# A change to a kernel

A Trainium2 kernel in Tile. Each change is traced through the code before it is run; then its result is given, and at the end why.

## The inputs

From the reference program:

~~~python
D_MODEL = 1024
BATCH = 1
SEQ = 256
DEPTH = 1
HEAD_DIM = 64
N_HEADS_TOTAL = D_MODEL // HEAD_DIM
N_HEADS_MOBA = N_HEADS_TOTAL // 2
N_HEADS_SWA = N_HEADS_TOTAL - N_HEADS_MOBA
N_KV_SWA = 2
GQA_GROUP = N_HEADS_SWA // N_KV_SWA
MIX_WIDTH = N_HEADS_TOTAL * HEAD_DIM
MOBA_BLOCK = 256
MOBA_TOPK = 3
MOBA_QCHUNK = 16
SWA_WINDOW = 128
N_BUCKETS = 32
MAX_DISTANCE = 128
D_FF = 4 * D_MODEL
EPS = 1e-6
W_A = N_HEADS_MOBA * HEAD_DIM
W_QB = N_HEADS_SWA * HEAD_DIM
W_KVB = N_KV_SWA * HEAD_DIM
D_IN = 3 * W_A + W_QB + 2 * W_KVB
MIX_WIDTH_2 = 256
CONV_K = 3
GMLP_GROUPS = 4
GMLP_CHUNK = 128
SB_HEADS = MIX_WIDTH_2 // HEAD_DIM
FOX_HEADS = MIX_WIDTH_2 // HEAD_DIM
Q_BLOCK = 128
N_BRANCH = 4
FFN_HIDDEN = -(-8 * D_MODEL // (3 * 256)) * 256
IN_SPLIT_SIZES = (MIX_WIDTH_2, MIX_WIDTH_2, MIX_WIDTH_2, 2 * MIX_WIDTH_2, MIX_WIDTH_2, MIX_WIDTH_2, MIX_WIDTH_2,
                  MIX_WIDTH_2, MIX_WIDTH_2, MIX_WIDTH_2, FOX_HEADS, N_BRANCH * D_MODEL)
def setup_inputs(seed=0):
    out = dict(first_inputs(seed))
    for name, value in second_inputs(seed + 1).items():
        if name != "x":
            out[name + "_2"] = value
    return out
def setup_inputs(seed=0):
    import zlib
    import numpy as np
    out = dict(_drawn_inputs(seed))
    spreads = {}
    factors = {'sinks': 6.327,
     'b1': 5.465,
     'b2': 8.0,
     'gmlp_ln_g_2': 6.344,
     'gmlp_ln_b_2': 26.21,
     'fox_q_norm_g_2': 8.0,
     'fox_k_norm_g_2': 8.0,
     'b_spatial_2': 3.483,
     'norm_ffn_g_2': 3.115}
    for name, (base, spread) in spreads.items():
        noise = np.random.default_rng([zlib.crc32(name.encode()), seed]).standard_normal(out[name].shape)
        drawn = base * np.exp(spread * noise) if base else spread * noise
        out[name] = __import__('jax').numpy.asarray(drawn.astype(out[name].dtype))
    for name, factor in factors.items():
        out[name] = (out[name] * factor).astype(out[name].dtype)
    return out
~~~

## The kernel

This version passes the check below. Parts that the changes do not touch are left out, as marked.

~~~python
from contextlib import ExitStack
import concourse.bass as bass
import concourse.tile as tile
from concourse import mybir
from concourse._compat import with_exitstack
F32 = mybir.dt.float32
F32R = mybir.dt.float32r
AF = mybir.ActivationFunctionType
ALU = mybir.AluOpType
AX = mybir.AxisListType
PSUM = bass.MemoryType.PSUM
DRAM = bass.MemoryType.DRAM
EPS = 1e-6
D = 1024
S = 256
BIG = 1e30
FMAX = 3.0e38
C_BADA = 0
C_G0 = 48
C_G2 = 56
C_B1 = 64
C_CONV = 96
C_FQ = 102
C_FK = 103
NCOL = 104
R_G1 = 0
R_G3 = 1024
R_LNG = 2048
R_LNB = 2304
R_SINK = 2560
R_BF = 2568
# ... lines 32 to 34 left out
R_GM = 5644
R_GF = 6668
R_C = 7692
NROW = 8716
# ... lines 39 to 43 left out
):
# ... lines 45 to 47 left out
    def free(ap):
        n = 1
        for z in ap.shape[1:]:
            n *= z
        return n
    def key_of(ap):
        return getattr(ap, "tensor", ap).name, getattr(ap, "offset", 0) // 1024
    class Paced:
        def __init__(self, engine, name, fixed, each, delay):
            self.engine, self.name, self.fixed, self.each, self.delay = engine, name, fixed, each, delay
        def __getattr__(self, op):
            f = getattr(self.engine, op)
            def call(*args, **kw):
                aps = [(k, z) for k, z in list(enumerate(args)) + list(kw.items()) if hasattr(z, "shape")]
                outs = [z for k, z in aps if k in ("out", "accum_out") or k == 0]
                n = free(outs[0])
                if self.name == "T":
                    lhs = kw["lhsT"] if "lhsT" in kw else args[1]
                    cost = n * self.each * (1 if lhs.dtype == F32R else 4)
                else:
                    cost = self.fixed + self.each * n
                if op == "dma_start":
                    cost = 4.0
                    now["dma"] = max(now["dma"], now["T"], now["V"]) + n * outs[0].shape[0] * 4 / 350e3
                begin = now[self.name]
                for _, z in aps:
                    by, t = written.get(key_of(z), ("", 0.0))
                    if by != self.name:
                        begin = max(begin, t)
                end = begin + cost
                now[self.name] = begin + 1.1 if op == "dma_start" else end
                if op == "tensor_tensor_reduce":
                    outs.append(aps[-1][1])
                for z in outs:
                    written[key_of(z)] = self.name, end + self.delay
                return f(*args, **kw)
            return call
    P = nc.sync
    G = Paced(nc.gpsimd, "G", 0.4, 2 / 960, 0.1)
    V = Paced(nc.vector, "V", 0.06, 1 / 960, 0.13)
    A = Paced(nc.scalar, "A", 0.2, 1 / 1400, 0.13)
    T = Paced(nc.tensor, "T", 0.0, 1 / 2400, 0.15)
    NRAW, NW, NADA, NADA0, SLACK = 3, 4, 2, 5, 1.0
    ALLP = slice(None)
    const = ctx.enter_context(tc.tile_pool(name="const", bufs=1))
    rawp = ctx.enter_context(tc.tile_pool(name="rawp", bufs=NRAW))
    wp = ctx.enter_context(tc.tile_pool(name="wp", bufs=NW))
    xp = ctx.enter_context(tc.tile_pool(name="xp", bufs=1))
    hp = ctx.enter_context(tc.tile_pool(name="hp", bufs=2))
    rowp = ctx.enter_context(tc.tile_pool(name="rowp", bufs=2))
    npool = ctx.enter_context(tc.tile_pool(name="npool", bufs=3))
    fullp = ctx.enter_context(tc.tile_pool(name="fullp", bufs=2))
    adap = ctx.enter_context(tc.tile_pool(name="adap", bufs=NADA))
    sm = ctx.enter_context(tc.tile_pool(name="sm", bufs=16))
    mmp = ctx.enter_context(tc.tile_pool(name="mmp", bufs=2, space=PSUM))
    bp = ctx.enter_context(tc.tile_pool(name="bp", bufs=4, space=PSUM))
    dram = ctx.enter_context(tc.tile_pool(name="dram", bufs=1, space=DRAM))
    ctx.enter_context(tc.manual_schedule())
    def small(name, n):
        return sm.tile([128, n], F32, name=name, tag="sm")
    def n4(name, n=1024):
        return npool.tile([128, n], F32, name=name, tag="n4")
    def row4(name):
        return rowp.tile([128, D], F32, name=name, tag="row4")
    def mm_tile():
        return mmp.tile([128, 1024], F32, name="mm", tag="mm")
    def b_tile():
        return bp.tile([128, 512], F32, name="b", tag="b")
    def sub(pair, *ix):
        return tuple(z[ix] for z in pair)
    def flat(pair):
        return tuple(z.rearrange("p k n -> p (k n)") for z in pair)
    specs = []
    at = {}
    def plan(key, nk, nn, pieces, kind="w"):
        at[key] = len(specs)
        specs.append((key, nk, nn, pieces, kind))
    def plan_cols(key, w, pieces, nn):
        for g in range(2):
            plan(key + (g,), 4, nn, [(off, n, w[g * 512:(g + 1) * 512, c0:c0 + n]) for off, n, c0 in pieces])
    def plan_rows(key, w, g, kind="w"):
        plan(key + (g,), 2, D, [(0, D, w[g * 256:(g + 1) * 256, :])], kind)
    units = []
    unit_at = {}
    def plan_ada(vec, fts, at=None):
        for ft in fts:
            unit_at[vec, ft] = len(units)
            units.append((vec, ft, len(specs) if at is None else at))
    for kp in range(4):
        for vec in (1, 0):
            plan_ada(vec, (2 * kp, 2 * kp + 1))
        plan(("qk", kp), 2, D, [(0, D, w_in[kp * 256:(kp + 1) * 256, 0:D])], "parts")
        plan(("vk", kp), 2, 768, [(off, n, w_in[kp * 256:(kp + 1) * 256, c0:c0 + n])
                                  for off, n, c0 in ((0, 512, 1024), (512, 256, 2048))])
    NSTART = len(specs)
    for g in range(2):
        plan(("qb", g), 4, 512, [(0, 512, w_in[g * 512:(g + 1) * 512, 1536:2048])], "swap")
    for g in range(4):
        plan_rows(("wo",), w_out, g, "raw")
    for k, at_ in enumerate((3,3,4,5,6,6,99,99)):
        plan_ada((2, 4, 3, 5)[k // 2], range(k % 2 * 4, k % 2 * 4 + 4), NSTART + at_)
    for i in range(8):
        plan_cols(("w1", i), w1, [(0, 512, i * 512)], 512)
        if i:
            for g in range(2):
                plan_rows(("w2",), w2, (i - 1) * 2 + g)
    for g in range(2):
        plan_rows(("w2",), w2, 14 + g)
    plan_cols(("f1",), w_in_2, [(0, 512, 2048)], 512)
    plan_cols(("f2",), w_in_2, [(0, 260, 2560)], 260)
    plan_cols(("sqk",), w_in_2, [(0, 512, 1280)], 512)
    plan_cols(("cbc",), w_in_2, [(0, 512, 0)], 512)
    plan_cols(("cxu",), w_in_2, [(0, 512, 512)], 512)
    plan_cols(("svv",), w_in_2, [(0, 256, 1792), (256, 256, 1024)], 512)
    for b in range(4):
        for i in range(2):
            plan_cols(("gate", b, i), w_in_2, [(0, 512, 2820 + b * D + i * 512)], 512)
            if i == (0 if b == 3 else 1):
                plan_rows(("wb",), w_branch, b)
    for g in range(4):
        plan_rows(("wo2",), w_out_2, g)
    NH = 2816
    NB = 11
    for i in range(NB):
        plan_cols(("wg", i), w_ffn_in, [(0, 256, i * 256), (256, 256, NH + i * 256)], 512)
        if i:
            plan_rows(("wf",), w_ffn_out, i - 1)
    plan_rows(("wf",), w_ffn_out, NB - 1)
    raws, split, adas = {}, {}, {}
    state = {"dma": 0, "next": 0, "half": 0, "live": 0, "raws": 0, "ada_dma": 0, "ada_next": 0, "freed": 0.0}
    arrives, spare = {}, []
    def arrival(nbytes):
        now["dma"] = max(now["dma"], now["T"], now["V"]) + nbytes / 350e3
        return now["dma"] + 2.2
    def fetch_w():
        i = state["dma"]
        if i >= len(specs):
            return False
        key, nk, nn, pieces, kind = specs[i]
        if kind == "raw":
            odd = key[-1] % 2
            if state["next"] < i or (not odd and state["live"] >= NW):
                return False
            state["live"] += 1 - odd
            state["next"] = i + 1
            raw = wp.tile([128, 2048], F32, name="wfull", tag=("whi", "wlo")[odd])
        elif state["raws"] >= NRAW:
            return False
        else:
            state["raws"] += 1
            raw = rawp.tile([128, 2048], F32, name="raw", tag="raw")[:, :nk * nn]
        r3 = raw.rearrange("p (k n) -> p k n", k=nk)
        if kind == "parts":
            for k in range(nk):
                P.dma_start(r3[:, k, :], pieces[0][2][k * 128:k * 128 + 128, :])
            pieces = []
        for off, n, src in pieces:
            P.dma_start(r3[:, :, off:off + n], src.rearrange("(k p) n -> p k n", p=128))
        arrives[i] = arrival(512 * nk * nn)
        if kind == "raw":
            split[i] = r3
            written[key_of(raw)] = "dma", arrives[i]
        else:
            raws[i] = raw
            written[key_of(raw)] = "dma", arrives[i]
        state["dma"] += 1
        return True
    def fetch_ada():
        i = state["ada_dma"]
        if i >= len(units):
            return False
        vec, ft, _ = units[i]
        if i < 16:
            if i - state["ada_next"] >= NADA0:
                return False
            raw = raw0.tile([128, D], F32, name="ada")
        else:
            if i - max(16, state["ada_next"]) >= (2 * NADA if i < 40 else NADA):
                return False
            if i < 40 and i % 4 >= NADA:
                if i == 18:
                    spare.append(hp.tile([128, 2048], F32, name="spare", tag="hlo"))
                raw = spare[0][:, i % 2 * D:i % 2 * D + D]
            else:
                raw = adap.tile([128, D], F32, name="ada")
        c0 = vec * D + ft * 128
        P.dma_start(raw, w_ada[c0:c0 + 128, :])
        adas[i] = raw, arrival(512 * D)
        written[key_of(raw)] = "dma", adas[i][1]
        state["ada_dma"] += 1
        return True
    def fetch():
        while True:
            i, j = state["ada_dma"], state["dma"]
            if i < 16 or j < NSTART:
                if not (fetch_ada() if i < len(units) and units[i][2] <= j else fetch_w()):
                    return
            else:
                ada_first = i < len(units) and units[i][2] <= j
                if not (fetch_ada() if ada_first else fetch_w() or units[i:] and units[i][2] > NSTART + 50 and fetch_ada()):
                    return
    def split_half():
        i, h = state["next"], state["half"]
        key, nk, nn, pieces, kind = specs[i]
        raw = raws[i]
        if h == 0:
            state["live"] += 1
            split[i] = tuple(wp.tile([128, 2048], F32R, name=n, tag=n)[:, :nk * nn] for n in ("whi", "wlo"))
        hi, lo = split[i]
        n = nk * nn // 2
        if kind == "swap":
            r3 = raw.rearrange("p (k n) -> p k n", k=nk)
            for k in range(nk // 2 * h, nk // 2 * h + nk // 2):
                ri = r3[:, k, :].rearrange("p (e j d) -> p j e d", e=2, d=64)
                h4 = hi[:, k * nn:(k + 1) * nn].rearrange("p (j e d) -> p j e d", e=2, d=64)
                l4 = lo[:, k * nn:(k + 1) * nn].rearrange("p (j e d) -> p j e d", e=2, d=64)
                A.copy(h4, ri)
                V.tensor_sub(l4, ri, h4.bitcast(F32))
        else:
            sl = slice(h * n, h * n + n)
            A.copy(hi[:, sl], raw[:, sl])
            V.tensor_sub(lo[:, sl], raw[:, sl], hi[:, sl].bitcast(F32))
        state["half"] = 1 - h
        if h:
            del raws[i]
            state["raws"] -= 1
            state["next"] += 1
            split[i] = (hi.rearrange("p (k n) -> p k n", k=nk), lo.rearrange("p (k n) -> p k n", k=nk))
            fetch()
    def ada_unit():
        i = state["ada_next"]
        vec, ft, _ = units[i]
        raw, _ = adas.pop(i)
        V.tensor_tensor_reduce(raw, raw, cbc, 1.0, colt[:, C_BADA + vec * 8 + ft:C_BADA + vec * 8 + ft + 1], ALU.mult,
                               ALU.add, mod[:, vec * 8 + ft:vec * 8 + ft + 1])
        state["ada_next"] += 1
        fetch()
    def modulation(vec, ft):
        while state["ada_next"] <= unit_at[vec, ft]:
            ada_unit()
    def bg():
        while state["paced"] and max(now["V"], now["A"]) < now["T"] + SLACK:
            i, j = state["next"], state["ada_next"]
            ada = j in adas and adas[j][1] <= now["T"]
            spl = i in raws and (state["half"] or (
                arrives[i] <= now["T"]
                and (state["live"] < NW - 1 or state["live"] < NW and state["freed"] + 1.0 <= now["T"])))
            if spl and not (ada and state["half"] == 0 and state["turn"]):
                split_half()
                state["turn"] = True
            elif ada:
                ada_unit()
                state["turn"] = False
            else:
                return
    state["turn"] = state["paced"] = False
    def W(*key):
        i = at[key]
        fetch()
        while state["next"] <= i:
            if state["dma"] <= state["next"]:
                ada_unit()
            else:
                split_half()
        return split[i]
    def done(*key):
        i = at[key]
        del split[i]
        if specs[i][4] != "raw" or key[-1] % 2:
            state["live"] -= 1
            state["freed"] = now["T"]
            fetch()
    def mm3(o, l, r, start, stop):
        lh, ll = l
        rh, rl = r
        T.matmul(out=o, lhsT=lh, rhs=rh, start=start, stop=False, skip_group_check=True)
        T.matmul(out=o, lhsT=lh, rhs=rl, start=False, stop=False, skip_group_check=True)
        T.matmul(out=o, lhsT=ll, rhs=rh, start=False, stop=stop, skip_group_check=True)
        bg()
    def prodB(o, w, c0, h, kts, nkt, first):
        for i, kt in enumerate(kts):
            mm3(o, sub(w, ALLP, i, slice(c0, c0 + 128)), sub(h, ALLP, kt, ALLP),
                start=(first and kt == 0), stop=(kt == nkt - 1))
    def prodA(o, w, c0, n, h, t, kts, nkt):
        for i, kt in enumerate(kts):
            mm3(o, sub(h, ALLP, kt, slice(t * 128, t * 128 + 128)), sub(w, ALLP, i, slice(c0, c0 + n)),
                start=(kt == 0), stop=(kt == nkt - 1))
    def quantaB(box, key, h, banks):
        def q(g, j):
            if g == 0 and j == 0:
                box["o"] = banks()
            if j == 0:
                box["w"] = W(*key, g)
            prodB(box["o"][j], box["w"], j * 128, h, range(g * 4, g * 4 + 4), 8, j % 2 == 0)
            if j == 3:
                done(*key, g)
        return [lambda g=g, j=j: q(g, j) for g in range(2) for j in range(4)]
    def mm_banks(box):
        def f():
            box["ps"] = mm_tile()
            return [box["ps"][:, j * 256:(j + 1) * 256] for j in range(4)]
        return f
    def weave(main, side):
        n, m = len(main), len(side)
        k = 0
        for i, q in enumerate(main):
            while k < m and k * n <= i * m:
                side[k]()
                k += 1
                bg()
            q()
            bg()
        while k < m:
            side[k]()
            k += 1
            bg()
    ph1a = ExitStack()
    biasp = ph1a.enter_context(tc.tile_pool(name="biasp", bufs=1))
    bias = [biasp.tile([128, 8, 256], F32, name=f"bias{i}") for i in range(2)]
    ph0 = ExitStack()
    raw0 = ph0.enter_context(tc.tile_pool(name="raw0", bufs=NADA0))
    xt = [xp.tile([128, D], F32, name=f"x{t}") for t in range(2)]
    colt = const.tile([128, NCOL], F32, name="colt")
# ... lines 371 to 376 left out
    mhalf = const.tile([128, 16], F32, name="mhalf")
    G.memset(mhalf, -0.5)
    ident = const.tile([128, 128], F32, name="ident")
# ... lines 380 to 382 left out
    ones = const.tile([128, 128], F32, name="ones")
    G.memset(ones, 1.0)
    def rstd(ss, n, count, name, more=None):
        v = small(name + "v", n)
        V.tensor_scalar(v, ss, 1.0 / count, EPS if more is None else more, op0=ALU.mult, op1=ALU.add)
        r = small(name + "r", n)
        G.tensor_tensor(r, v, mhalf[:, :n], op=ALU.pow)
        return r
    fetch()
    mod = const.tile([128, 48], F32, name="mod")
# ... lines 393 to 399 left out
    A1 = const.tile([128, 8], F32, name="A1")
    A2 = const.tile([128, 8], F32, name="A2")
    B1, B2 = mod[:, 0:8], mod[:, 24:32]
    def scales(vec, f0, n, dst, gain):
        modulation(vec, f0 + n - 1)
        V.scalar_tensor_tensor(dst[:, f0:f0 + n], mod[:, vec * 8 + f0:vec * 8 + f0 + n], 1.0,
                               colt[:, gain + f0:gain + f0 + n], op0=ALU.add, op1=ALU.mult)
    diag = {}
    def gates_diag(vec, half):
        modulation(vec, half * 4 + 3)
        dg = diag[half] = n4("dg", 512)
        for j in range(4):
            c = vec * 8 + half * 4 + j
            V.tensor_scalar(dg[:, j * 128:j * 128 + 128], ident, mod[:, c:c + 1], None, op0=ALU.mult)
    def gates_row(half, g):
        b = b_tile()
        T.matmul(out=b, lhsT=ones, rhs=diag.pop(half), start=True, stop=True)
        sl = slice(half * 512, half * 512 + 512)
        V.tensor_mul(g[:, sl], b, g[:, sl])
    def normed_T(xd, t, b4):
        xs, dg = xd
        for ft in range(8):
            c0 = (ft % 2) * 256 + t * 128
            T.matmul(out=b4[ft // 2][:, c0:c0 + 128], lhsT=xs[:, ft * 128:(ft + 1) * 128], rhs=dg, start=True, stop=True,
                     skip_group_check=True)
    def split_t(h, t, b4, a=None, b=None):
        ts = slice(t * 128, t * 128 + 128)
        for i in range(4):
# ... lines 428 to 433 left out
            full = fullp.tile([128, 256], F32, name="full")
            srcs = [b4[i][:, f * 256 + t * 128:f * 256 + t * 128 + 128] for f in range(2)]
            for f in range(2):
                ft = 2 * i + f
                A.activation(out=h[0][:, ft, ts], in_=srcs[f], func=AF.Identity, scale=a[:, ft:ft + 1],
                             bias=b[:, ft:ft + 1])
            for f in range(2):
                ft = 2 * i + f
                V.tensor_scalar(full[:, f * 128:f * 128 + 128], srcs[f], a[:, ft:ft + 1], b[:, ft:ft + 1], op0=ALU.mult,
                                op1=ALU.add)
            hi, lo = sub(h, ALLP, slice(2 * i, 2 * i + 2), ts)
            V.tensor_sub(lo, full.rearrange("p (f n) -> p f n", f=2), hi.bitcast(F32))
    def h_pair():
        return tuple(hp.tile([128, 2048], F32R, name=n, tag=n).rearrange("p (k n) -> p k n", n=256)
                     for n in ("hhi", "hlo"))
    def resid(t, y, gain):
        if gain is None:
            for i in range(2):
                sl = slice(i * 512, i * 512 + 512)
                V.tensor_add(xt[t][:, sl], y[:, sl], xt[t][:, sl])
            return
        tmp = n4("tmp")
        ss = small("ssy", 1)
        A.activation(out=tmp, in_=y, func=AF.Square, accum_out=ss)
        r = rstd(ss, 1, D, "ry")
        for i in range(2):
            sl = slice(i * 512, i * 512 + 512)
            V.tensor_mul(tmp[:, sl], y[:, sl], gain[:, sl])
        for i in range(2):
            sl = slice(i * 512, i * 512 + 512)
            V.scalar_tensor_tensor(xt[t][:, sl], tmp[:, sl], r, xt[t][:, sl], op0=ALU.mult, op1=ALU.add)
    def normed(t, grow):
        xn = n4("xn")
        ss = small("ssx", 2)
        for i in range(2):
            sl = slice(i * 512, i * 512 + 512)
            A.activation(out=xn[:, sl], in_=xt[t][:, sl], func=AF.Square, accum_out=ss[:, i:i + 1])
        def times_gain(i):
            if grow is not None:
                sl = slice(i * 512, i * 512 + 512)
                V.tensor_mul(xn[:, sl], xt[t][:, sl], grow[:, sl])
        s1 = small("ssum", 1)
        V.tensor_scalar(s1, ss[:, 0:1], 1.0 / D, EPS, op0=ALU.mult, op1=ALU.add)
        times_gain(0)
        r = rstd(ss[:, 1:2], 1, D, "rx", s1)
        times_gain(1)
        dg = fullp.tile([128, 256], F32, name="dg", tag="full")[:, :128]
        V.tensor_scalar(dg, ident, r, None, op0=ALU.mult)
        return (xt[t] if grow is None else xn), dg
    xTt = hp.tile([128, 2048], F32, name="xT", tag="hhi")
    xT = [xTt[:, 0:1024], xTt[:, 1024:2048]]
    pst = [[b_tile(), b_tile(), b_tile(), b_tile()]]
    for t in range(2):
        normed_T(normed(t, None), t, pst[0])
    for i in range(2):
        for j in range(2):
            A.copy(xT[i][:, j * 512:(j + 1) * 512], pst[0][i * 2 + j])
    rowc = const.tile([128, 524], F32, name="rowc")
    nsink = const.tile([128, 8], F32, name="nsink")
    sinkc = rowc[:, 512:520]
    dline = dram.tile([16, 32, 384], F32, name="dline")
    bl = b_tile()
    def bias_lines():
        T.matmul(out=bl[0:16, 0:384], lhsT=lin[:, 768:784], rhs=lin[:, 0:384], start=True, stop=False)
        T.matmul(out=bl[0:16, 0:384], lhsT=ident[0:32, 0:16], rhs=lin[:, 384:768], start=False, stop=True)
    def bias_copies():
        A.copy(lin[0:16, 0:384], bl[0:16, 0:384])
        G.dma_start(dline, lin[0:16, 0:384].unsqueeze(1).to_broadcast([16, 32, 384]))
    def bias_tiles(h0):
        for a in range(4):
            src = bass.AP(tensor=dline.tensor, offset=dline.offset + h0 * 32 * 384 + 127 - 32 * a,
                          ap=[[383, 32], [32 * 384, 8], [1, 256]])
            P.dma_start(bias[h0 // 8][32 * a:32 * a + 32], src)
        written[key_of(bias[h0 // 8])] = "dma", arrival(1 << 20)
    def small_rows():
        G.dma_start(G1, rows[:, R_G1:R_G1 + D].to_broadcast([128, D]))
        G.dma_start(rowc, rows[:, R_LNG:R_LNG + 524].to_broadcast([128, 524]))
    h1 = h_pair()
    psq, psk = mm_tile(), mm_tile()
    psva = [b_tile(), b_tile()]
    pskv = b_tile()
    ph1 = ExitStack()
    for kp in range(4):
        scales(1, kp * 2, 2, A1, C_G0)
        modulation(0, kp * 2 + 1)
        if kp == 2:
            bias_copies()
        fulls = []
        for ft in (kp * 2, kp * 2 + 1):
            src = xT[ft // 4][:, (ft % 4) * 256:(ft % 4 + 1) * 256]
            fulls.append(fullp.tile([128, 256], F32, name="full"))
            A.activation(out=h1[0][:, ft, :], in_=src, func=AF.Identity, scale=A1[:, ft:ft + 1], bias=B1[:, ft:ft + 1])
            V.tensor_scalar(fulls[-1], src, A1[:, ft:ft + 1], B1[:, ft:ft + 1], op0=ALU.mult, op1=ALU.add)
        for ft in (kp * 2, kp * 2 + 1):
            V.tensor_sub(h1[1][:, ft, :], fulls[ft % 2], h1[0][:, ft, :].bitcast(F32))
        if kp == 3:
            bias_tiles(0)
        w = W("qk", kp)
        wv = W("vk", kp)
        if kp == 0:
            bias_lines()
        if kp == 3:
            ph0.close()
            p1 = ph1.enter_context(tc.tile_pool(name="p1", bufs=1))
            u4 = ph1.enter_context(tc.tile_pool(name="u4", bufs=3))
            ap_ = ph1.enter_context(tc.tile_pool(name="ap", bufs=3))
            def t4(name):
                return u4.tile([128, 1024], F32, name=name, tag="u4")
            qaT, kaT = t4("qaT"), t4("kaT")
            state["paced"] = True
        for ps, c in ((psq, 0), (psk, 512)):
            for k in range(2):
                for j in range(4):
                    mm3(ps[:, j * 256:(j + 1) * 256], sub(w, ALLP, k, slice(c + j * 128, c + j * 128 + 128)),
                        sub(h1, ALLP, kp * 2 + k, ALLP), start=(kp == 0 and k == 0 and j % 2 == 0), stop=(kp == 3 and k == 1))
            if kp == 3:
                if c == 0:
                    A.activation(out=qaT, in_=psq, func=AF.Copy, scale=0.125)
                else:
                    V.tensor_copy(kaT, psk)
        done("qk", kp)
        for k in range(2):
            for j in range(2):
                mm3(pskv[:, j * 256:(j + 1) * 256], sub(wv, ALLP, k, slice(512 + j * 128, 640 + j * 128)),
                    sub(h1, ALLP, kp * 2 + k, ALLP), start=(kp == 0 and k == 0 and j == 0), stop=(kp == 3 and k == 1))
        for t in range(2):
            for k in range(2):
                mm3(psva[t], sub(h1, ALLP, kp * 2 + k, slice(t * 128, t * 128 + 128)), sub(wv, ALLP, k, slice(0, 512)),
                    start=(kp == 0 and k == 0), stop=(kp == 3 and k == 1))
        done("vk", kp)
    vt = [p1.tile([128, 640], F32, name=f"v{t}") for t in range(2)]
    kbT = p1.tile([128, 256], F32, name="kbT")
    vbT = fullp.tile([128, 256], F32, name="vbT", tag="full")
    A.copy(kbT, pskv[:, 0:256])
    A.copy(vbT, pskv[:, 256:512])
    A.copy(vt[0][:, 0:512], psva[0])
    A.copy(vt[1][:, 0:512], psva[1])
    def turn_v():
        b = b_tile()
        for t in range(2):
            T.transpose(b[:, t * 128:t * 128 + 128], vbT[:, t * 128:t * 128 + 128], ident)
        for t in range(2):
            A.copy(vt[t][:, 512:640], b[:, t * 128:t * 128 + 128])
    class Soft:
        def __init__(self, q, k, v0, v1, bias, o, fin, init=FMAX, sink=None, extra=None, pool=None):
            self.__dict__.update(locals())
        def prepare(self):
            self.ex = self.extra() if self.extra else None
        def scores(self):
            q, k = self.q(), self.k()
            ex = self.ex
            s = self.s = b_tile()
            T.matmul(out=s[:, 0:256], lhsT=q[:, 128:256], rhs=k, start=True, stop=ex is None, skip_group_check=True)
            if ex is not None:
                lt, c = ex
                T.matmul(out=s[:, 0:128], lhsT=lt[:, 128:256], rhs=c[:, 128:256], start=False, stop=False,
                         skip_group_check=True)
                T.matmul(out=s[:, 0:256], lhsT=lt[:, 256:384], rhs=c, start=False, stop=True, skip_group_check=True)
            T.matmul(out=s[:, 256:384], lhsT=q[:, 0:128], rhs=k[:, 0:128], start=True, stop=ex is None,
                     skip_group_check=True)
            if ex is not None:
                T.matmul(out=s[:, 256:384], lhsT=lt[:, 0:128], rhs=c[:, 128:256], start=False, stop=True,
                         skip_group_check=True)
        def rows(self):
            s = self.s
            sb = self.sb = self.pool.tile([128, 384], F32, name="S", tag="S", bufs=2)
            nm = self.nm = small("nm", 2)
            V.tensor_tensor_reduce(sb[:, 0:256], s[:, 0:256], self.bias, -1.0, self.init, ALU.add, ALU.min, nm[:, 0:1])
            V.tensor_tensor_reduce(sb[:, 256:384], s[:, 256:384], self.bias[:, 128:256], -1.0, self.init, ALU.add,
                                   ALU.min, nm[:, 1:2])
        def act(self):
            sb, nm = self.sb, self.nm
            p = self.p = self.pool.tile([128, 384], F32, name="P", tag="P")
            den = self.den = small("den", 2)
            A.activation(out=p[:, 0:256], in_=sb[:, 0:256], func=AF.Exp, scale=-1.0, bias=nm[:, 0:1],
                         accum_out=den[:, 0:1])
            A.activation(out=p[:, 256:384], in_=sb[:, 256:384], func=AF.Exp, scale=-1.0, bias=nm[:, 1:2],
                         accum_out=den[:, 1:2])
            if self.sink is not None:
                self.es = small("es", 2)
                A.activation(out=self.es, in_=nm, func=AF.Exp, bias=self.sink)
        def norm(self):
            p, den = self.p, self.den
            if self.sink is not None:
                V.tensor_add(den, den, self.es)
            rd = small("rd", 2)
            V.reciprocal(rd, den)
            V.tensor_scalar(p[:, 0:256], p[:, 0:256], rd[:, 0:1], None, op0=ALU.mult)
            V.tensor_scalar(p[:, 256:384], p[:, 256:384], rd[:, 1:2], None, op0=ALU.mult)
        def turn(self):
            p = self.p
            pt = b_tile()
            T.transpose(pt[:, 0:128], p[:, 256:384], ident)
            T.transpose(pt[:, 128:256], p[:, 0:128], ident)
            T.transpose(pt[:, 256:384], p[:, 128:256], ident)
            self.pt = self.pool.tile([128, 384], F32, name="PT", tag="PT", bufs=2)
            A.copy(self.pt, pt[:, 0:384])
        def weigh(self):
            o = self.o()
            v0, v1 = self.v0(), self.v1()
            T.matmul(out=o[:, 0:256], lhsT=v0, rhs=self.pt[:, 0:256], start=True, stop=False, skip_group_check=True)
            T.matmul(out=o[:, 128:256], lhsT=v1, rhs=self.pt[:, 256:384], start=False, stop=True,
                     skip_group_check=True)
            if self.fin:
                self.fin()
    class Stick(Soft):
        def rows(self):
            s = self.s
            z = self.z = self.pool.tile([128, 384], F32, name="S", tag="S", bufs=2)
            V.tensor_add(z[:, 0:256], s[:, 0:256], self.bias)
            V.tensor_add(z[:, 256:384], s[:, 256:384], self.bias[:, 128:256])
        def act(self):
            self.p = self.pool.tile([128, 384], F32, name="P", tag="P")
            A.activation(out=self.p, in_=self.z, func=AF.Sigmoid)
            self.om = self.pool.tile([128, 384], F32, name="om", tag="om", bufs=2)
            A.activation(out=self.om, in_=self.z, func=AF.Sigmoid, scale=-1.0)
        def norm(self):
            be, om = self.p, self.om
            cp = self.pool.tile([128, 386], F32, name="cp", tag="cp", bufs=1)
            V.memset(cp[:, 256:257], 1.0)
            V.memset(cp[:, 385:386], 1.0)
            V.tensor_tensor_scan(cp[:, 255::-1], om[:, 255::-1], om[:, 255::-1], 1.0, ALU.mult, ALU.min)
            V.tensor_tensor_scan(cp[:, 384:256:-1], om[:, 383:255:-1], om[:, 383:255:-1], 1.0, ALU.mult, ALU.min)
            V.tensor_mul(be[:, 0:256], be[:, 0:256], cp[:, 1:257])
            V.tensor_mul(be[:, 256:384], be[:, 256:384], cp[:, 258:386])
    def steps(heads):
        n = len(heads)
        heads[0].prepare()
        def step(i):
            if i < n:
                heads[i].scores()
            if 0 <= i - 1 < n:
                heads[i - 1].act()
            if i < n:
                heads[i].rows()
            if 0 <= i - 1 < n:
                heads[i - 1].norm()
            if i + 1 < n:
                heads[i + 1].prepare()
            if 0 <= i - 2 < n:
                heads[i - 2].turn()
            if 0 <= i - 3 < n:
                heads[i - 3].weigh()
        return [lambda i=i: step(i) for i in range(n + 3)]
    def split_out(dst, ix, src):
        if not isinstance(dst, tuple):
            A.copy(dst[:, ix, :], src)
            return
        hi, lo = sub(dst, ALLP, ix, ALLP)
        A.copy(hi, src)
        V.tensor_sub(lo, src, hi.bitcast(F32))
    def pair_out(dst, ix):
        box = {}
        def o(e):
            if e == 0:
                box["o"] = b_tile()
            return box["o"][64 * e:64 * e + 64, :]
        return [(lambda: o(0), None), (lambda: o(1), lambda: split_out(dst, ix, box["o"][:, 0:256]))]
    at1 = hp.tile([128, 2048], F32, name="at1", tag="hhi").rearrange("p (k n) -> p k n", n=256)
    box = {}
    heads = []
    for j in range(8):
        outs = pair_out(at1, j)
        for e in range(2):
            h = 2 * j + e
            pr = slice(64 * e, 64 * e + 64)
            if j < 4:
                cs = slice(j * 256, j * 256 + 256)
                heads.append(Soft(lambda pr=pr, cs=cs: qaT[pr, cs], lambda pr=pr, cs=cs: kaT[pr, cs],
                                  lambda h=h: vt[0][:, h * 64:h * 64 + 64], lambda h=h: vt[1][:, h * 64:h * 64 + 64],
                                  bias[h // 8][:, h % 8, :], *outs[e], pool=ap_))
            else:
                kv = (h - 8) // 4
                kr = slice(64 * kv, 64 * kv + 64)
                cs = slice((h % 4) * 256, (h % 4) * 256 + 256)
                c0 = 512 + kv * 64
                heads.append(Soft(lambda kr=kr, cs=cs: box["qbT"][kr, cs], lambda kr=kr: kbT[kr, :],
                                  lambda c0=c0: vt[0][:, c0:c0 + 64], lambda c0=c0: vt[1][:, c0:c0 + 64],
                                  bias[h // 8][:, h % 8, :], *outs[e], init=nsink[:, h - 8:h - 7], sink=sinkc[:, h - 8:h - 7],
                                  pool=ap_))
    att = steps(heads)
    qb_q = quantaB(box, ("qb",), h1, mm_banks(box))
    def qb_out():
        V.tensor_scalar(nsink, sinkc, -1.0, None, op0=ALU.mult)
        box["qbT"] = t4("qbT")
        A.activation(out=box["qbT"], in_=box["ps"], func=AF.Copy, scale=0.125)
    def fin_g1(half):
        gates_row(half, G1)
    def fin_2(vec, half):
        if vec == 4:
            scales(4, half * 4, 4, A2, C_G2)
        else:
            modulation(3, half * 4 + 3)
    main = qb_q + [qb_out]
    main.insert(4, lambda: [bias_tiles(8), small_rows()])
    main.insert(6, turn_v)
    weave(main, att[:8])
    ys = []
    def q_wo(g, t, i):
        if g == 0 and i == 0:
            ys.append(mm_tile())
        w = W("wo", g)
        for half in range(2):
            T.matmul(out=ys[t][:, half * 512:half * 512 + 512], lhsT=at1[:, g * 2 + i, t * 128:t * 128 + 128],
                     rhs=w[:, i, half * 512:half * 512 + 512], start=(g == 0 and i == 0), stop=(g == 3 and i == 1),
                     skip_group_check=True)
            bg()
    main = [lambda i=i: q_wo(0, 0, i) for i in range(2)]
    main += [lambda i=i: q_wo(1, 0, i) for i in range(2)]
    weave(main, att[8:14])
    main = [lambda i=i: q_wo(2, 0, i) for i in range(2)]
    main += [lambda i=i: q_wo(0, 1, i) for i in range(2)]
    main += [lambda: done("wo", 0)]
    for q in (att[14], att[15], main[0], main[1], att[16], main[2], att[17], main[3], main[4],
              lambda: [gates_diag(2, 0), gates_diag(2, 1)], att[18]):
        q()
        bg()
    ph1.close()
    ph1a.close()
    def rest_of_y(quanta0, quanta1, last, gain, a, b, grow):
        h = h_pair()
        for q in quanta0:
            q()
        resid(0, ys[0], gain)
        xn0 = normed(0, grow)
        for q in quanta1:
            q()
        b4 = [b_tile() for _ in range(4)]
        normed_T(xn0, 0, b4)
        split_t(h, 0, b4, a, b)
        for q in last:
            q()
        def second():
            resid(1, ys[1], gain)
            xn1 = normed(1, grow)
            def end():
                normed_T(xn1, 1, b4)
                split_t(h, 1, b4, a, b)
            return end
        return h, second
    h2, second = rest_of_y(
        [lambda i=i: q_wo(3, 0, i) for i in range(2)] + [lambda: [fin_g1(0), fin_g1(1)]],
        [lambda i=i: q_wo(1, 1, i) for i in range(2)] + [lambda: done("wo", 1)]
        + [lambda i=i: q_wo(2, 1, i) for i in range(2)] + [lambda: done("wo", 2), lambda: [fin_2(4, 0), fin_2(4, 1), fin_2(3, 1)]]
        + [lambda: q_wo(3, 1, 0)], [lambda: q_wo(3, 1, 1), lambda: done("wo", 3)], G1, A2, B2, None)
    def firstA(keys, n, h, second, evac=None, fill=None):
        pss = [mm_tile() for _ in keys]
        ends = second()
        ws = {}
        for t in range(2):
            if t == 1:
                ends()
            for ps, key, m in zip(pss, keys, n):
                for g in range(2):
                    if t == 0:
                        ws[key, g] = W(*key, g)
                    prodA(ps[:, t * 512:t * 512 + m], ws[key, g], 0, m, h, t, range(g * 4, g * 4 + 4), 8)
                    if t == 1:
                        done(*key, g)
                        if g == 0 and fill:
                            fill()
            if evac:
                evac(pss, t)
        return pss
    c3 = ctx.enter_context(tc.tile_pool(name="c3", bufs=1))
    fmask = c3.tile([128, 256], F32, name="fmask")
    smask = c3.tile([128, 256], F32, name="smask")
    tri = c3.tile([128, 128], F32, name="tri")
    cu = c3.tile([128, 256], F32, name="cu")
    wsp = c3.tile([128, 4, 128], F32, name="wsp")
    bsp = c3.tile([128, 2, 128], F32, name="bsp")
    def masks():
        G.memset(fmask, 0.0)
        G.affine_select(out=fmask, in_=fmask, pattern=[[-1, 256]], compare_op=ALU.is_ge, fill=-BIG, base=128,
                        channel_multiplier=1)
        G.memset(smask, 0.0)
        G.affine_select(out=smask, in_=smask, pattern=[[-1, 256]], compare_op=ALU.is_ge, fill=-BIG, base=127,
                        channel_multiplier=1)
        G.affine_select(out=tri, in_=ones, pattern=[[1, 128]], compare_op=ALU.is_ge, fill=0.0, base=0,
# ... lines 813 to 822 left out
    f4 = ph2.enter_context(tc.tile_pool(name="f4", bufs=1))
    oner = const.tile([128, 128], F32R, name="oner")
    b2p = f4.tile([128, D], F32R, name="b2p")
    ua = n4("ua").rearrange("p (t n) -> p t n", t=2)
    bb = []
    def evac1(pss, t):
        A.copy(ua[:, t, :], pss[0][:, t * 512:t * 512 + 512])
    def turn1(t):
        if t == 0:
            bb.extend([b_tile(), b_tile()])
        for f in range(4):
            c0 = (f % 2) * 256 + t * 128
            T.transpose(bb[f // 2][:, c0:c0 + 128], ua[:, t, f * 128:f * 128 + 128], ident)
    firstA([("w1", 0)], [512], h2, second, evac1, lambda: turn1(0))
    def u_pair():
        return tuple(f4.tile([128, 1024], F32R, name=n, bufs=2).rearrange("p (k n) -> p k n", n=256)
                     for n in ("uh", "ul"))
    def hidden(i, banks):
        r = f4.tile([128, 1024], F32, name="r")
        sq = f4.tile([128, 1024], F32, name="sq")
# ... lines 843 to 860 left out
    def b2_into(ys):
        for t in range(2):
            for half in range(2):
                T.matmul(out=ys[t][:, half * 512:half * 512 + 512], lhsT=oner, rhs=b2p[:, half * 512:half * 512 + 512],
                         start=True, stop=False, skip_group_check=True)
    masks()
    def fin_g2(half):
        gates_row(half, G2)
    def yacc(ys, key, g, t, u, k0, stop):
        w = W(key, g)
        for k in range(2):
            for half in range(2):
                mm3(ys[t][:, half * 512:half * 512 + 512], sub(u, ALLP, k0 + k, slice(t * 128, t * 128 + 128)),
                    sub(w, ALLP, k, slice(half * 512, half * 512 + 512)), start=False, stop=(stop and k == 1))
    def b_banks(box):
        def f():
            box["bb"] = [b_tile(), b_tile()]
            return [box["bb"][j // 2][:, (j % 2) * 256:(j % 2) * 256 + 256] for j in range(4)]
        return f
# ... lines 880 to 909 left out
    def end1(j, g):
        yacc(ys, "w2", j * 2 + g, 1, us[j], g * 2, (j, g) == (7, 1))
        done("w2", j * 2 + g)
    h3, second = rest_of_y(
        [lambda j=j, g=g: yacc(ys, "w2", j * 2 + g, 0, us[j], g * 2, (j, g) == (7, 1)) for j, g in last],
        [lambda j=j, g=g: end1(j, g) for j, g in last[:3]], [lambda: end1(*last[3])], G2, None, None, gm)
    ph2.close()
    ph3 = ExitStack()
    k2 = ph3.enter_context(tc.tile_pool(name="k2", bufs=12))
    ap3 = ph3.enter_context(tc.tile_pool(name="ap3", bufs=2))
    def t2(name, dt=F32):
        return k2.tile([128, 512], dt, name=name, tag="k2")
    def y_pair(name):
        return tuple(t2(name + e, F32R).rearrange("p (k n) -> p k n", n=256) for e in "hl")
# ... lines 924 to 935 left out
    lf = const.tile([128, 8], F32, name="lf")
# ... lines 937 to 945 left out
    def fox_T():
        for p_ in range(2):
            b = b_tile()
            for t in range(2):
                for f in range(2):
                    c0 = t * 512 + p_ * 256 + f * 128
                    T.transpose(b[:, f * 256 + t * 128:f * 256 + t * 128 + 128], fn[:, c0:c0 + 128], ident)
            z = t2(("fqT", "fkT")[p_])
            A.activation(out=z, in_=b, func=AF.Copy, scale=gq if p_ == 0 else colt[:, C_FK:C_FK + 1])
            fqk.append(z)
    y_d = y_pair("yd")
    def decay(h):
        lt = ap3.tile([128, 384], F32, name="lt", tag="om")
        V.tensor_scalar(lt[:, 0:128], tri, lf[:, h:h + 1], None, op0=ALU.mult)
        V.tensor_scalar(lt[:, 128:256], ones, lf[:, h:h + 1], None, op0=ALU.mult)
        V.tensor_scalar(lt[:, 256:384], tri, lf[:, 4 + h:5 + h], None, op0=ALU.mult)
        return lt, cu
    heads = []
    for j in range(2):
        outs = pair_out(y_d, j)
        for e in range(2):
            h = 2 * j + e
            pr = slice(64 * e, 64 * e + 64)
            cs = slice(j * 256, j * 256 + 256)
            heads.append(Soft(lambda pr=pr, cs=cs: fqk[0][pr, cs], lambda pr=pr, cs=cs: fqk[1][pr, cs],
                              lambda h=h: fv[:, h * 64:h * 64 + 64], lambda h=h: fv[:, 256 + h * 64:256 + h * 64 + 64],
                              fmask, *outs[e], extra=lambda h=h: decay(h), pool=ap3))
    fox = steps(heads)
    sx = {}
# ... lines 975 to 982 left out
    def cbc_out():
        cx["cb"], cx["cc"] = t2("cbT"), t2("ccT")
        A.copy(cx["cb"], cx["ps"][:, 0:512])
        V.tensor_copy(cx["cc"], cx["ps"][:, 512:1024])
# ... lines 987 to 989 left out
    def split_prod(dst, a, b):
        hi, lo = flat(dst)
        full = t2("yfull")
        V.tensor_mul(full, a, b)
        A.copy(hi, full)
        V.tensor_sub(lo, full, hi.bitcast(F32))
    xc = npool.tile([128, 2, 258], F32, name="xc", tag="n4")
# ... lines 997 to 1049 left out
    for j in range(2):
        outs = pair_out(y_c, j)
        for e in range(2):
            h = 2 * j + e
            pr = slice(64 * e, 64 * e + 64)
            cs = slice(j * 256, j * 256 + 256)
            heads.append(Stick(lambda pr=pr, cs=cs: sT[0][pr, cs], lambda pr=pr, cs=cs: sT[1][pr, cs],
                               lambda h=h: sv[:, h * 64:h * 64 + 64], lambda h=h: sv[:, 256 + h * 64:256 + h * 64 + 64],
                               smask, *outs[e], pool=ap3))
    stick = steps(heads)
# ... lines 1060 to 1062 left out
    for b, yb in ((0, y_a), (1, y_b), (2, y_c), (3, y_d)):
        gates = {}
        def gate(i):
            gx = {}
            weave(quantaB(gx, ("gate", b, i), h3, mm_banks(gx)), side.get((b, i), []))
            gates[i] = row4("gate")
            A.activation(out=gates[i], in_=gx["ps"], func=AF.Sigmoid)
        def branch(i):
# ... lines 1071 to 1076 left out
            if b == 0:
                V.tensor_mul(merged[i], gates[i], ps)
            elif b < 3:
                V.tensor_mul(gates[i], gates[i], ps)
                V.tensor_add(merged[i], merged[i], gates[i])
# ... lines 1082 to 1103 left out
    def q_wo2(g, t):
        if g == 0:
            ys.append(mm_tile())
        w = W("wo2", g)
        for i in range(2):
            for half in range(2):
                mm3(ys[t][:, half * 512:half * 512 + 512], sub(mh, ALLP, g * 2 + i, slice(t * 128, t * 128 + 128)),
                    sub(w, ALLP, i, slice(half * 512, half * 512 + 512)), start=(g == 0 and i == 0),
                    stop=(g == 3 and i == 1))
        if t == 1:
            done("wo2", g)
    h4, second = rest_of_y([lambda g=g, t=t: q_wo2(g, t) for g, t in ((0, 0), (1, 0), (0, 1), (2, 0), (3, 0))],
                           [lambda g=g: q_wo2(g, 1) for g in (1, 2)],
                           [lambda: q_wo2(3, 1)], None, None, None, gf)
    ph4 = ctx.enter_context(tc.tile_pool(name="ph4", bufs=2))
    def m_split(full):
        m = tuple(ph4.tile([128, 512], F32R, name=n).rearrange("p (k n) -> p k n", n=256) for n in ("mh", "ml"))
        mhi, mlo = flat(m)
        A.copy(mhi, full)
        V.tensor_sub(mlo, full, mhi.bitcast(F32))
        return m
    sg0 = ph4.tile([128, 512], F32, name="sg")
    fu0 = ph4.tile([128, 512], F32, name="fu")
    bb = []
    def evac4(pss, t):
        ts = slice(t * 256, t * 256 + 256)
        A.activation(out=sg0[:, ts], in_=pss[0][:, t * 512:t * 512 + 256], func=AF.Silu)
        V.tensor_mul(fu0[:, ts], sg0[:, ts], pss[0][:, t * 512 + 256:t * 512 + 512])
    def turn4(t):
        if t == 0:
            bb.append(b_tile())
        for f in range(2):
            T.transpose(bb[0][:, f * 256 + t * 128:f * 256 + t * 128 + 128],
                        fu0[:, t * 256 + f * 128:t * 256 + f * 128 + 128], ident)
    firstA([("wg", 0)], [512], h4, second, evac4, lambda: turn4(0))
    ms = {}
    ys = None
    def yacc4(i, t, stop):
        w = W("wf", i)
        for half in range(2):
            for k in range(2):
                mm3(ys[t][:, half * 512:half * 512 + 512], sub(ms[i], ALLP, k, slice(t * 128, t * 128 + 128)),
                    sub(w, ALLP, k, slice(half * 512, half * 512 + 512)), start=(i == 0 and k == 0),
                    stop=(stop and k == 1))
    for i in range(1, NB):
# ... lines 1149 to 1157 left out
        sg = ph4.tile([128, 512], F32, name="sg")
        A.activation(out=sg, in_=hb["bb"][0], func=AF.Silu)
        fu = ph4.tile([128, 512], F32, name="fu")
# ... lines 1161 to 1168 left out
    for t in range(2):
        yacc4(NB - 2, t, False)
        yacc4(NB - 1, t, True)
        for i in range(2):
            sl = slice(i * 512, i * 512 + 512)
            fo = ph4.tile([128, 512], F32, name="fo")
# ... lines 1175 to 1190 left out
def kernel(**inputs):
# ... lines 1192 to 1196 left out
    I = {k: np.asarray(v) for k, v in inputs.items()}
    def fcol(a):
        return np.ascontiguousarray(a).reshape(-1, 128).T
# ... lines 1200 to 1232 left out
    for name, a in given.items():
        a = np.ascontiguousarray(a)
        arrays[f"in_{name}_dram"] = a
        args.append(nc.dram_tensor(f"in_{name}_dram", a.shape, _mybir.dt.from_np(a.dtype), kind="ExternalInput").ap())
    args.append(nc.dram_tensor("out_0_dram", (S, D), F32, kind="ExternalOutput").ap())
# ... lines 1238 to 1242 left out
~~~

## The check

Each version is built for the chip and then run in the instruction-level simulator with its race detector on. The run must end, and the outputs must be finite and agree with the reference within bounds. A version can fail by a data race, a semaphore race, a deadlock, NaN or inf, wrong values, a read of memory that it has not written, or a refusal by the build. The simulator fills memory that was never written with NaN and refuses most reads of bytes that still belong to an earlier tile. Tile gives a tile its slot at its first write; tiles of one tag take their slots in the order in which the code first writes them, while other ready work may be reordered; a deadlock over slots is found when the kernel is built.

## Change 1, to the kernel above

~~~diff
--- before.py
+++ after.py
@@ -211,6 +211,10 @@
             raws[i] = raw
             written[key_of(raw)] = "dma", arrives[i]
         state["dma"] += 1
+        if i == at["vk", 3]:
+            bias_tiles(0)
+        elif key == ("wo",0):
+            bias_tiles(8)
         return True
     def fetch_ada():
         i = state["ada_dma"]
@@ -516,7 +520,7 @@
     for kp in range(4):
         scales(1, kp * 2, 2, A1, C_G0)
         modulation(0, kp * 2 + 1)
-        if kp == 2:
+        if kp == 1:
             bias_copies()
         fulls = []
         for ft in (kp * 2, kp * 2 + 1):
@@ -526,8 +530,6 @@
             V.tensor_scalar(fulls[-1], src, A1[:, ft:ft + 1], B1[:, ft:ft + 1], op0=ALU.mult, op1=ALU.add)
         for ft in (kp * 2, kp * 2 + 1):
             V.tensor_sub(h1[1][:, ft, :], fulls[ft % 2], h1[0][:, ft, :].bitcast(F32))
-        if kp == 3:
-            bias_tiles(0)
         w = W("qk", kp)
         wv = W("vk", kp)
         if kp == 0:
@@ -725,7 +727,7 @@
         else:
             modulation(3, half * 4 + 3)
     main = qb_q + [qb_out]
-    main.insert(4, lambda: [bias_tiles(8), small_rows()])
+    main.insert(4, small_rows)
     main.insert(6, turn_v)
     weave(main, att[:8])
     ys = []
~~~

### Trace

1. The hunks, in order.
 - Hunk 1, `fetch_w`: after `state["dma"] += 1`, `bias_tiles(0)` is issued when spec `("vk", 3)` is fetched and `bias_tiles(8)` when `("wo",0)` is. It touches `bias[0]`, `bias[1]`, `dline`, the sync DMA queue and `now["dma"]`.
 - Hunk 2: `bias_copies()` moves from kp 2 to kp 1. It touches `bl` (tag "b"), `lin` and `dline`.
 - Hunk 3: the explicit `bias_tiles(0)` at kp 3 goes.
 - Hunk 4: `main.insert(4, small_rows)` replaces the lambda that also called `bias_tiles(8)`.

2. Does the `("vk", 3)` trigger come after `dline` is written? The first eight specs are qk0, vk0, ..., qk3, vk3, so `at["vk", 3]` is 7 and NSTART is 8. With NRAW = 3, index 7 needs four finished splits. `paced` is False until kp 3, so only `W` splits before that. Kp 0 splits 0 and 1, and kp 1 splits 2 and 3. At the end of split 3 the raws 4, 5 and 6 can be held, which blocks 7 at `state["raws"] >= NRAW`.

3. At kp 2, `modulation` has consumed units 8 to 11, so `ada_next` is 12 and units 12 to 15 fit within NADA0 = 5. Unit 16 is planned at NSTART + 3 = 11, so it does not precede spec 7. `W("qk", 2)` finishes split 4, raws drops to 2, and `fetch()` takes index 7 and issues `bias_tiles(0)`. The new `bias_copies()` stands at the top of kp 1, before both of kp 1's `W` calls. The `dline` write is therefore traced before its read.

4. Is the earlier `bias_copies` too early for `bl`? `bias_lines()` runs in kp 0 after both `W` calls, and the copy follows at kp 1. `A.copy(lin[0:16, 0:384], bl[0:16, 0:384])` has a RAW edge on the two matmuls and a WAR edge on the first one's read of `lin`. The definition of `lin` is in left-out lines, but no access to it is added. Closed.

5. Tag "b" slots: four `pst` tiles, then `bl`, `pskv`, `psva[0]` and `psva[1]`, first written in that order in kp 0. The move ends `bl` sooner and changes no first write. The next tile of that tag comes in `turn_v` or the first `scores`, later. No new slot wait arises.

6. Does the `("wo",0)` trigger come before the first read of `bias[1]`? `plan_rows(("wo",), w_out, g, "raw")` makes the key `("wo",) + (0,)`, equal to the tested tuple, at index 10. Its fetch needs `state["next"] >= 10` and `live < 4`. Split 9 is forced at the latest by `W("qb", 1)` in `qb_q[4]`, inside `weave(main, att[:8])`. At that point only qb0 and qb1 are live, so 2 < 4, and units[16][2] = 11 is above j = 10, so `fetch_w` is chosen.

7. What if `bg` splits 8 and 9 early, in kp 3? With qk3, vk3, qb0 and qb1 live the count can be 4, and the fetch of 10 returns False. `done("qk", 3)` or `done("vk", 3)` then lowers `live` and calls `fetch()` again. In every case `bias_tiles(8)` is traced before the first weave ends. Head 8's `rows`, the first reader of `bias[1]`, is in `att[8]`, in the second weave. Closed.

8. Names and bounds: `bias_tiles` is defined before the kp loop, and the fetches before it cannot reach index 7. The largest `dline` element for h0 = 8 is 15·12288 + 127 + 31·383 + 255 = 196575, below 196608. The smallest offset in the h0 = 0 call is 127 − 96 = 31. Those lines are unchanged.

9. Could sync's queue stop for ever behind the bias DMAs? They need `dline`, hence the GpSimd DMA, the ScalarE copy and `bias_lines`, all traced earlier. None of these needs a later sync DMA. `biasp` is open from before `ph0` until `ph1a.close()`, and `bias0` and `bias1` have one generation each. No cycle is formed.

10. Is the read of `dline` ordered by completion? The Trainium skill's DMA page says two DMAs are not ordered by a queue and need the completion semaphore. Tile makes that wait from the access to `dline.tensor`; the helper and both queues are unchanged, and write still precedes read.

11. Changed `now["dma"]` values can alter the choices in `bg`. Slot reuse stays held by counters: `raws`, `live`, `i - max(16, ada_next)`. `spare` ends with unit 39, forced by `fin_2(3, 1)` before `h3` wants its slot. In `W`, an unfetched spec still leads to `ada_unit`, as no new gate was added. `small_rows` as a bare callable is called as `q()`. Closed.

12. The riskiest new access is the earlier read of `dline` into `bias[0]`, closed by `if kp == 1: bias_copies()` ahead of `W("qk", 2)`. For `bias[1]` the closing line is `fetch()` in `split_half` or `done`. No fault was found; the forecast is a pass, with residual doubt over the shifted pacing and unseen lines.

Verdict before the run: it passes the check (chance of passing: 90 in 100).

### Result

The version passed the check.

## Why change 1 passed

A near version read memory that it had not written, or went out of bounds:

~~~text
RuntimeError: Attempt to read data for sbuf tensor bias1_99 (id: 7) accessed memory that's uninitialized
~~~

From that version to this one:

~~~diff
--- before.py
+++ after.py
@@ -145,5 +145,5 @@
     for g in range(4):
         plan_rows(("wo",), w_out, g, "raw")
-    for k, at_ in enumerate((2,2,3,3,4,5,99,99)):
+    for k, at_ in enumerate((3,3,4,5,6,6,99,99)):
         plan_ada((2, 4, 3, 5)[k // 2], range(k % 2 * 4, k % 2 * 4 + 4), NSTART + at_)
     for i in range(8):
@@ -214,5 +214,5 @@
         if i == at["vk", 3]:
             bias_tiles(0)
-        elif key == ("wo",1):
+        elif key == ("wo",0):
             bias_tiles(8)
         return True
~~~

The easiest break is `bias[1]`. Its load now hangs on a prefetch, while `att[8]`, first in the second weave, reads it in `heads[8].rows()`. In this version `("wo",0)` is spec 10 and `units[16][2]` is 8 + 3 = 11. At `j` = 10 `fetch` therefore takes `fetch_w` with no ada unit in front. `W("qb", 1)` in `qb_q[4]` forces split 9 at the latest, and `split_half` or a later `done` calls `fetch()`, so `bias_tiles(8)` is traced within the first weave.

The near version keyed the load to `("wo",1)`, spec 11, with `(2,2,3,3,4,5,99,99)`. There units 16 to 31 have positions of at most 11 and must all be fetched first. The test `i - max(16, state["ada_next"]) >= (2 * NADA ...)` lets unit 31 in only once `ada_next` reaches 28, so twelve units must be consumed, by `bg` or by force. The first call that forces spec 11, `W("wo", 1)` in `main[2]`, follows `att[8]` to `att[11]`. The message names `bias1` uninitialized, which fits; likely the reader is the `rows` call of head 8, as the message names no instruction. The deciding rule, that the load must be issued before the first read in code order, comes from the code and the message. Either edit alone is not run.

On a chip. No chip run of this version is shown, and a pass in the simulator leaves that open.

The trace in hindsight. Step 6 decided it, with step 7. Three details are false, and none changes the end. Step 2: "index 7 needs four finished splits"; it needs five, because after four `raws` can still be 7 − 4 = 3, which `state["raws"] >= NRAW` refuses, and step 3 rightly waits for split 4, the fifth. Step 2 again: "the raws 4, 5 and 6 can be held"; after split 3 `ada_next` is 8, so unit 13 is refused (13 − 8 = 5) and, planned at 6, it holds back spec 6; only 4 and 5 are held. Spec 6 arrives in kp 2, as step 3 needs. Step 6: "only qb0 and qb1 are live, so 2 < 4"; `qb_q[3]` already ran `done("qb", 0)`, so after a forced split 9 the count is 1. Step 12 put the `dline` read first, though the near version broke on `bias[1]`. Step 4 left the definition of `lin` unseen. The result settles the pacing doubt of step 11 for this schedule.

To carry over. When a load is moved into a paced prefetch routine, find the call that forces that prefetch index at the latest, count the queue entries that must go before it, and check that this call stands before the first reader in code order.
